# A change to a kernel

A Trainium2 kernel in raw Bass. Each change is traced through the code before it is run; then its result is given, and at the end why.

## The inputs

From the reference program:

~~~python
D_MODEL = 1024
BATCH = 1
SEQ = 512
DEPTH = 2
GRID_W = 64
CTX_LEN = 256
D_MIX = D_MODEL
D_FOURIER = D_MIX // 2
FOURIER_GROUPS = 8
FOURIER_GW = D_FOURIER // FOURIER_GROUPS
D_MLSTM = D_MIX - D_FOURIER
MLSTM_HEADS = 4
MLSTM_HD = D_MLSTM // MLSTM_HEADS
N_GATE = 4 * MLSTM_HEADS
D_IN = D_FOURIER + 2 * D_MLSTM + N_GATE
CONV_K = 3
CHUNK = 128
D_FF = 2816
N_MOD = 9
FFN_RES = 0.5
EPS = 1e-6
kernel_name = "hybrid_fourier_mlstm_macaron_dit"
_drawn_inputs = setup_inputs
def setup_inputs(seed: int = 0) -> dict:
    key = jax.random.key(seed)
    ks = jax.random.split(key, 20)
    nrm = lambda k, shape, s: jax.random.normal(k, shape, jnp.float32) * s
    forget_bias = jnp.linspace(3.0, 6.0, MLSTM_HEADS, dtype=jnp.float32)
    gb = nrm(ks[14], (DEPTH, 4, MLSTM_HEADS), 0.1)
    gb = gb + jnp.stack([jnp.zeros_like(forget_bias), forget_bias,
                         jnp.zeros_like(forget_bias), forget_bias])[None]
    return {
        "x": nrm(ks[0], (BATCH, SEQ, D_MODEL), 1.0),
        "c": nrm(ks[1], (BATCH, D_MODEL), 1.0),
        "ctx": nrm(ks[2], (BATCH, CTX_LEN, D_MODEL), 1.0),
        "c_ctx": nrm(ks[3], (D_MODEL,), 1.0),
        "w_ada": nrm(ks[4], (DEPTH, D_MODEL, N_MOD * D_MODEL), 0.5 * D_MODEL ** -0.5),
        "b_ada": nrm(ks[5], (DEPTH, N_MOD * D_MODEL), 0.02),
        "norm_w": 1.0 + nrm(ks[6], (DEPTH, 6, D_MODEL), 0.05),
        "w_ff_in": nrm(ks[7], (DEPTH, 2, D_MODEL, 2 * D_FF), D_MODEL ** -0.5),
        "w_ff_out": nrm(ks[8], (DEPTH, 2, D_FF, D_MODEL), D_FF ** -0.5),
        "w_in": nrm(ks[9], (DEPTH, D_MODEL, D_IN), D_MODEL ** -0.5),
        "w_fmix": nrm(ks[10], (DEPTH, FOURIER_GROUPS, FOURIER_GW, FOURIER_GW), FOURIER_GW ** -0.5),
        "conv_w": nrm(ks[11], (DEPTH, CONV_K, CONV_K, D_MLSTM), (CONV_K * CONV_K) ** -0.5),
        "conv_b": nrm(ks[12], (DEPTH, D_MLSTM), 0.02),
        "w_qkv": nrm(ks[13], (DEPTH, 3, MLSTM_HEADS, MLSTM_HD, MLSTM_HD), MLSTM_HD ** -0.5),
        "gate_b": gb,
        "mlstm_norm_w": 1.0 + nrm(ks[15], (DEPTH, D_MLSTM), 0.05),
        "w_out": nrm(ks[16], (DEPTH, D_MIX, D_MODEL), D_MIX ** -0.5),
    }
def setup_inputs(seed=0):
    import zlib
    import numpy as np
    out = dict(_drawn_inputs(seed))
    spreads = {}
    factors = {'conv_b': 3.072, 'mlstm_norm_w': 4.469}
    for name, (base, spread) in spreads.items():
        noise = np.random.default_rng([zlib.crc32(name.encode()), seed]).standard_normal(out[name].shape)
        drawn = base * np.exp(spread * noise) if base else spread * noise
        out[name] = __import__('jax').numpy.asarray(drawn.astype(out[name].dtype))
    for name, factor in factors.items():
        out[name] = (out[name] * factor).astype(out[name].dtype)
    return out
~~~

## The kernel

This version passes the check below. Parts that the changes do not touch are left out, as marked.

~~~python
from contextlib import ExitStack, contextmanager
import numpy as np
import concourse.bass as bass
from concourse import mybir
F32 = mybir.dt.float32
F32R = mybir.dt.float32r
BF16 = mybir.dt.bfloat16
ALU = mybir.AluOpType
ACT = mybir.ActivationFunctionType
AX_X = mybir.AxisListType.X
P = 128
D = 1024
KC = D // P
SEQ, CTX = 512, 256
TOK = SEQ + CTX
NT, NTL = TOK // P, SEQ // P
# ... lines 17 to 19 left out
HEADS, HD = 4, 128
GW = 384
GT = GW // P
# ... lines 23 to 25 left out
NEG = -1e30
START = 1
HV = HD + 1
XN = 2 * KC * TOK
# ... lines 30 to 35 left out
A_FW = A_QKVW + 12 * P
A_TRI = A_FW + 4 * P
A_DFTG = A_H + 2 * HG - 256
A_CONV = A_H + HG + 8 * GW
A_GATE = A_CONV + HEADS * TOK
A_DFT = 0
A_XAB = A_DFT + 4 * SEQ // 2 + 2 * CTX
# ... lines 43 to 51 left out
    slot = hj = y = done = proj = mix = gate = fast = 0
# ... lines 53 to 100 left out
        base = self.n
# ... lines 102 to 107 left out
def scan_k(d, t):
    return (t + 2) % NT if d == 0 else NT - 1 - t
# ... lines 110 to 114 left out
    first = sub["groups"][0]
# ... lines 116 to 121 left out
def build(nc, x_in, w_ada0, w_ada_t, c_row_in, w_ff_in, w_ff_out, w_in, w_gates, w_out, w_qkv, cvec_in, gate_b_in,
          b_col_in, nw_col_in, nw_out_in, convw_in, convb_in, hn_w_in, fmix_in, dft_l_in, dft_c_in, dft_g_in, tri_in, x_out, gate_out_rows, nm_store, out):
    ctx = ExitStack()
    with ctx:
        def sb(name, shape, dt=F32):
            return ctx.enter_context(nc.sbuf_tensor(name, shape, dt))
# ... lines 128 to 133 left out
        xn_lo = inner.enter_context(nc.sbuf_tensor("xn_lo", [P, KC, TOK], F32R))
        inner.close()
        arena = sb("arena", [P, XN + 2 * HG])
        hj_all = sb("hj_all", [P, 2, 4, GW], F32R)
# ... lines 138 to 149 left out
        ident = sb("ident", [P, P])
# ... lines 151 to 164 left out
        ps = ctx.enter_context(nc.psum_tensor("ps", [P, 8, 512], F32))
# ... lines 166 to 208 left out
        def pair_out(par0, i, a):
            dst = pair_at(par0, i)[a]
# ... lines 211 to 213 left out
        def fast_out(sub, g, f):
            if sub["final"]:
                dst = hid_w[:, f:f + 1, g * sub["wide"]:(g + 1) * sub["wide"]]
            else:
                dst = hid[:, g, f:f + 1, :]
# ... lines 219 to 236 left out
        def gate_out(sub, f, part):
            b, col, _, wd = part
# ... lines 239 to 243 left out
        mixT = hid
# ... lines 245 to 247 left out
        fmix_w = at(A_FW, 4 * P).rearrange("p (f n) -> p f n", f=4)
        dft_l = at(A_DFT, 4 * SEQ // 2).rearrange("p (t s) -> p t s", t=4)
        dft_c = at(A_DFT + 4 * SEQ // 2, 2 * CTX).rearrange("p (t s) -> p t s", t=2)
        dft_g = at(A_DFTG, 256)
        tri = at(A_TRI, 2 * P).rearrange("p (d t) -> p d t", d=2)
        xab = at(A_XAB, NT * P).rearrange("p (t n) -> p t n", t=NT)
        place = {"gate": A_GATE, "head": A_HEAD}
        def small(n, which="gate", end=A_DFTG):
            place[which] += n
            assert place[which] <= end
            return at(place[which] - n, n)
        ab = at(A_GATE, 256)
        g16 = small(NT * 16)
        g_fold = small(16)
        g_abs = small(48).rearrange("p (a h) -> p a h", h=4)
        lfs = small(64).rearrange("p (d k h) -> p d k h", d=2, k=8)
        igs = small(64).rearrange("p (d k h) -> p d k h", d=2, k=8)
        b_tok = small(64)
        r_tok = small(64)
        r_row = small(P)
        cm_row = small(P)
        m_row = small(P)
        d_row = small(P)
# ... lines 271 to 299 stand in the diff
        for name in (
            "c_in silu_one row_spread first_part x_late mod_made mod_act early_consts consts pool_consts ada0_used x_in "
            "w_raw0 w_raw1 w_hi w_lo w_used "
            "ada_raw ada_used c_row silu_row fin_mm fin_read gate_cols row_mm gate_sb gate_st silu_c "
            "silu h_done hj_hi hj_lo "
# ... lines 305 to 313 stand in the diff
        S["ada0_raw"] = [ctx.enter_context(nc.semaphore(f"s_ada0_raw{i}")) for i in range(8)]
        N_SLOTS = SUBS[-1]["slot"] + SUBS[-1]["in_slots"] + SUBS[-1]["k_slots"]
        block = ctx.enter_context(nc.Block())
        def tail_steps(sub):
            for k in range(LEAD, 2 * LEAD):
                yield k, sub["slot"] + k, k - LEAD, k % 2
# ... lines 320 to 369 left out
        def mixer_act(act, sub, split_w, first_out, late_split, load_constants):
            m, n0 = sub["mix"], sub["slot"]
            outs = head_tiles(sub)
            n_out = sum(sub["groups"])
            ctx_out = n_out == NT
# ... lines 375 to 421 left out
            nc.scalar.activation(qkv_w[:, 0].rearrange("p h e -> p (h e)"), ps[:, 6, :], ACT.Copy,
                                 scale=float(HD) ** -0.5).then_inc(S["qk_sb"], 1)
            act.wait_ge(S["g_m"], m + 1)
            nc.scalar.activation(dec0, dec0, ACT.Exp).then_inc(S["g_dec"], 1)
# ... lines 426 to 429 left out
            act.wait_ge(S["g_arg"], m + 1)
            em_v = em_arg.rearrange("p (d k h) -> p d k h", d=2, k=8)
            t_v = ps[:, 7, 0:192].rearrange("p (a d k h) -> p a d k h", a=3, d=2, k=8)
            for dst, src in ((em, em_v), (wi, t_v[:, 1]), (wst, t_v[:, 2])):
                nc.scalar.activation(dst[:, 0, 0:4, :], src[:, 0, 2:6, :], ACT.Exp)
                nc.scalar.activation(dst[:, 0, 4:6, :], src[:, 0, 0:2, :], ACT.Exp)
                ins = nc.scalar.activation(dst[:, 1, 0:6, :], src[:, 1, 5::-1, :], ACT.Exp)
# ... lines 437 to 443 stand in the diff
            split(8)
# ... lines 445 to 451 stand in the diff
                    src = ps[:, b0 + g, 0:w]
                    if a == 0:
                        to = dst[:, g * GW:g * GW + w]
                    else:
                        to = dst[:, g * GT:(g + 1) * GT, 0:HD]
                        src = src.rearrange("p (t n) -> p t n", n=P)
                    ins = nc.scalar.activation(to, src, ACT.Copy)
# ... lines 459 to 471 stand in the diff
                act.wait_ge(S["inter_mm"], md + 1)
                for t in outs[0] + outs[1]:
                    ins = nc.scalar.activation(num[:, d, t, :], ps[:, inter_bank[d] + t // GT, (t % GT) * HV:(t % GT + 1) * HV], ACT.Copy,
                                               scale=wi[:, d, t, h:h + 1])
                ins.then_inc(S["inter_rd"], 1)
            def deviation(h):
                act.wait_ge(S["hvar"], 4 * m + h + 1)
                nc.scalar.activation(den[:, 0, 0, 0:n_out], mv[:, 0:n_out, 1], ACT.Sqrt, bias=eps[:, 0:1]).then_inc(S["hstd"], 1)
            for h in range(HEADS):
                k = 4 * m + h
                if h:
                    nc.scalar.activation(warm, eps[:, 0:1], ACT.Sqrt)
# ... lines 484 to 505 stand in the diff
                    first_out(sub)
                weights(h, 1)
                weighted_inter(h, 0)
                weighted_inter(h, 1)
            deviation(HEADS - 1)
        def mixer_dve(dve, own, sub, split_w, first_out):
            m, n0, l = sub["mix"], sub["slot"], sub["l"]
            outs = head_tiles(sub)
            n_out = sum(sub["groups"])
# ... lines 515 to 519 left out
            def conv(h):
                dve.wait_ge(S["win_evac"], 12 * m + h + 1)
                src = xmT[:, h, 0:SEQ].rearrange("p (r c) -> p r c", c=64)
                dst = convT[:, h, 0:SEQ].rearrange("p (r c) -> p r c", c=64)
# ... lines 524 to 541 left out
                nc.vector.tensor_copy(acc[0:32, :, 0:GW], ps[0:32, 6:8, 0:GW]).then_inc(S["g_cp"], 1)
# ... lines 543 to 563 left out
                nc.vector.tensor_tensor(r_tok, igs.rearrange("p d k h -> p (d k h)"), ps[:, 7, 96:160], ALU.subtract).then_inc(S["g_r"], 1)
# ... lines 565 to 567 left out
                nc.vector.tensor_reduce(cols[0:64, 2:3], r_row[0:64], AX_X, ALU.max).then_inc(S["g_rmx"], 1)
# ... lines 569 to 571 left out
            def gates_m():
# ... lines 573 to 582 left out
                nc.vector.tensor_tensor(dec0, mprev0, mlast0, ALU.subtract).then_inc(S["g_m"], 1)
            def gates_rows():
                dve.wait_ge(S["g_bc"], m + 1)
                nc.vector.tensor_copy(dec, ps[:, 7, 420:484])
# ... lines 587 to 598 stand in the diff
                                               op1=ALU.subtract).then_inc(S["g_arg"], 1)
            split(2)
# ... lines 601 to 610 left out
            gates_max()
            gates_m()
# ... lines 613 to 619 stand in the diff
                if d == 0:
                    dve.wait_ge(S["qkv_sb"], 3 * (4 * m + h) + 2)
                nc.vector.tensor_tensor(wv[:, d], vtok, wst[:, d, :, h].unsqueeze(2).to_broadcast([P, NT, HV]), ALU.mult).then_inc(S["wv_sb"], 1)
            def states(h, d):
                md = 2 * (4 * m + h) + d
                if h:
                    dve.wait_ge(S["io_mm"], md - 1)
                dve.wait_ge(S["cloc_mm"], md + 1)
                for k in range(NT - 1):
                    col = scan_col(d, k, h)
# ... lines 630 to 634 left out
                ins.then_inc(S["cst_sb"], 1)
            def scores(h, d):
                md = 2 * (4 * m + h) + d
                dve.wait_ge(S["wt_sb"], md + 1)
# ... lines 639 to 645 stand in the diff
                return [(g, len(outs[g]), num[:, d, g * GT:g * GT + len(outs[g]), :]) for g in range(2)]
            def gather_intra(h, d):
                md = 2 * (4 * m + h) + d
                dve.wait_ge(S["inter_rd"], md + 1)
                dve.wait_ge(S["io_mm"], md + 1)
                for g, nt, ng in parts(d):
# ... lines 652 to 654 left out
                ins.then_inc(S["comb"], 1)
            def combine(h):
                own.wait()
                dve.wait_ge(S["comb"], 2 * (4 * m + h) + 2)
# ... lines 659 to 673 left out
            def normed(h):
# ... lines 675 to 678 left out
                ins.then_inc(S["hn"], 1)
            def mixed(h):
                dve.wait_ge(S["hnT"], 4 * m + h + 1)
                for g in range(2):
                    w = sub["groups"][g] * P
                    mg = mixT[:, g, 4 + h, 0:w]
                    b = 6 if h == HEADS - 1 else turn_out
                    ins = nc.vector.scalar_tensor_tensor(out=mg, in0=ps[:, b + g, 0:w], scalar=hn_w[:, l, h:h + 1], in1=mg,
                                                         op0=ALU.mult, op1=ALU.mult)
                ins.then_inc(S["mix_done"], 1)
# ... lines 689 to 697 stand in the diff
                values(h, 0)
                values(h, 1)
                if h:
# ... lines 701 to 710 stand in the diff
                gather_intra(h, 1)
                combine(h)
            normed(HEADS - 1)
            return mixed
        def head_out(pe, sub, h, b):
            mh = 4 * sub["mix"] + h
            n_out = sum(sub["groups"])
            gt = sub["groups"][0]
            pe.wait_ge(S["hn"], mh + 1)
            for t in range(n_out):
                ins = nc.tensor.transpose(ps[:, b + t // gt, (t % gt) * P:(t % gt + 1) * P], hsum(h)[:, t, :], ident[:])
            ins.then_inc(S["hnT"], 1)
        def mixer_pe(pe, sub, turn_late, banks_free):
            mm = nc.tensor.matmul
            m, n0 = sub["mix"], sub["slot"]
            outs = head_tiles(sub)
            n_out = sum(sub["groups"])
            ctx_out = n_out == NT
            def chunk(ch, groups):
# ... lines 730 to 742 left out
                ins.then_inc(S["lead_mm" if ch < 4 and groups == [0] else "w_used"], 1)
# ... lines 744 to 750 left out
            for ch in range(4):
                pe.wait_ge(S["lead_sb"], 4 * m + ch + 1)
                chunk(ch, [1])
            def fold_weights(h):
# ... lines 755 to 762 stand in the diff
            both = w_hi[n % 2][:, 0:KC * 32].rearrange("p (k j) -> p k j", k=KC)
            for k in range(KC):
                for i, xx in enumerate((xn_hi, xn_lo)):
                    for g in range(2):
                        ins = mm(ps[0:32, 6 + g, 0:GW], both[:, k, :], xx[:, k, g * GW:(g + 1) * GW],
                                 start=(k == 0 and i == 0), stop=(k == KC - 1 and i == 1))
            ins.then_inc(S["w_used"], 2)
            chunk(4, out_groups)
            pe.wait_ge(S["g_cp"], m + 1)
            for t in range(NT):
                ins = mm(ps[:, 7, t * 16:t * 16 + 16], acc[0:32, t // GT, (t % GT) * P:(t % GT + 1) * P], g_fold[0:32], start=True, stop=True)
            ins.then_inc(S["g_tok"], 1)
# ... lines 775 to 785 left out
            nc.tensor.transpose(ps[0:64, 7, 224:352], r_tok, ident[:]).then_inc(S["g_rT"], 1)
            chunk(7, out_groups)
            pe.wait_ge(S["g_rmx"], m + 1)
            mm(ps[0:1, 7, 352:416], cols[0:64, 2:3], ident[0:64, 0:64], start=True, stop=True).then_inc(S["g_rr"], 1)
            chunk(8, out_groups)
            pe.wait_ge(S["g_dec"], m + 1)
            mm(ps[0:64, 7, 416:417], mprev0, ones[0:1, 0:1], start=True, stop=True)
            mm(ps[0:64, 7, 417:418], mlast0, ones[0:1, 0:1], start=True, stop=True)
            mm(ps[:, 7, 420:484], ones[0:1, 0:1].to_broadcast([1, P]), dec0, start=True, stop=True).then_inc(S["g_bc"], 1)
            chunk(9, out_groups)
            chunk(10, out_groups)
            pe.wait_ge(S["g_rows"], m + 1)
# ... lines 798 to 810 stand in the diff
                        ins = mm(ps[:, b0 + g, 0:w], qkv_w[:, 0, h, :], convT[:, h, g * GW:g * GW + w], start=True, stop=True)
                    for t in range(g * GT, (g + 1) * GT) if a else ():
                        dst = ps[:, b0 + g, (t % GT) * P:(t % GT + 1) * P]
                        if a == 1:
                            ins = mm(dst, xmT[:, h, t * P:(t + 1) * P], qkv_w[:, 2, h, :], start=True, stop=True)
# ... lines 816 to 838 stand in the diff
                ins.then_inc(S["st_mm"], 1)
            def added(h, d):
                md = 2 * (4 * m + h) + d
# ... lines 842 to 849 stand in the diff
                ins.then_inc(S["cloc_mm"], 1)
# ... lines 851 to 858 stand in the diff
                             start=True, stop=True)
                ins.then_inc(S["inter_mm"], 1)
            def intra(h, d):
# ... lines 862 to 873 stand in the diff
                if h == 0:
# ... lines 875 to 900 stand in the diff
                    fold_weights(h)
# ... lines 902 to 922 stand in the diff
        @block.sync
        def _(sp):
            loop = plain_loop(sp)
            def load(n, par, src, width=SLOT, split=None):
                if not isinstance(n, int) or n >= 2:
                    sp.wait_ge(S["w_lo"], n - 1 + START)
                dst = raw[par][:, 0:width] if split is None else raw[par][:].rearrange("p (c n) -> p c n", c=split)
                sp.dma_start(dst, src).then_inc(S[f"w_raw{par}"], 16)
            def unit(count, half, u):
                l, h = divmod(half, HALVES)
                sp.wait_ge(S["ada_used"], 2 * count + START)
                src = w_ada_t[l].rearrange("(h u) p k -> u p h k", u=4)[u, :, h, :]
                sp.dma_start(acc[:].rearrange("p a n -> p (a n)"), src).then_inc(S["ada_raw"], 16)
            def first_half(i):
                src = w_ada0.rearrange("(k p) n -> p k n", p=P)[:, :, i * HB:(i + 1) * HB]
                sp.dma_start(ada0(i), src).then_inc(S["ada_first"][i], 16)
            def last_columns():
                src = w_ada0.rearrange("(k p) n -> p k n", p=P)[:, :, 3 * HB + 2 * P:4 * HB]
                sp.dma_start(ada0_part(), src).then_inc(S["ada_first"][2], 16)
            def first_units(i, units):
                for u in units:
                    sp.dma_start(ada0_t(i)[:, u, :], w_ada_t[0, 4 * i + u]).then_inc(S["ada0_raw"][4 * (i - 2) + u], 16)
# ... lines 945 to 964 stand in the diff
                sp.dma_start(dst, src).then_inc(S["early_consts"], 16)
            first_units(2, (0, 1))
# ... lines 967 to 977 left out
            for sub in SUBS:
# ... lines 979 to 1008 left out
                for g in range(len(sub["groups"])):
                    pb = (n0 + sub["in_slots"] + g * sub["k_slots"]) % 2
                    held = None
                    for s, n, par, what, st in out_steps(sub, g, loop, 0):
                        if sub["kind"] == "mix" or g or not isinstance(s, int) or s:
                            load(n, (pb + par) % 2, w[s], split=2)
                        if sub["fast"] and g == 0 and isinstance(s, int) and s == 1:
                            sp.wait_ge(S["prod"], 6 * ST * (sub["st"] + 1) - 1)
                            if sub["st"]:
                                sp.wait_ge(S["xs_out"], 16 * NT * sub["st"])
# ... lines 1019 to 1025 stand in the diff
            for p_ in range(NTL):
                sp.wait_ge(S["x_new"], SUBS[-1]["y"] + p_ + 1)
                sp.dma_start(out[p_], x[:, p_, :]).then_inc(S["out_dma"], 16)
            sp.wait_ge(S["out_dma"], 16 * NTL)
        @block.gpsimd
        def _(pool):
            nc.gpsimd.memset(ones[:, 0:1], 1.0)
            nc.gpsimd.memset(eps, EPS)
            nc.gpsimd.memset(ident[:], 0.0).then_inc(S["pool_consts"], 1)
            pool.wait_ge(S["pool_consts"], 1)
            nc.gpsimd.affine_select(out=ident[:], in_=ident[:], compare_op=ALU.not_equal, fill=1.0, base=0,
                                    pattern=[[-1, P]], channel_multiplier=1).then_inc(S["pool_consts"], 1)
            steps = Count(pool, S["fold"])
            def fold(sub, h):
# ... lines 1040 to 1069 left out
                if sum(sub["groups"]) == NT:
# ... lines 1071 to 1073 left out
                    steps.mark(nc.gpsimd.tensor_tensor(c2, cx[:, 1:P], cx[:, CTX - 1:P:-1], ALU.add))
                    steps.wait()
                    steps.mark(nc.gpsimd.tensor_tensor(cx[:, P + 1:CTX], cx[:, P - 1:0:-1], cx[:, P + 1:CTX], ALU.subtract))
                    steps.wait()
                    ins = nc.gpsimd.tensor_copy(cx[:, 1:P], c2)
# ... lines 1079 to 1084 stand in the diff
                for kh in range(2):
                    hi, lo = x_block(sub, kh, 0)
                    nc.gpsimd.tensor_tensor(t_raw(sub, kh), hi.bitcast(F32), lo.bitcast(F32), ALU.add).then_inc(S["t_x"], 1)
            def sums(sub, q, par, first=False, second=False):
                n, tq = q + (sub["slot"] + 2 * LEAD), q + ST * sub["st"]
# ... lines 1090 to 1092 left out
                if second:
                    pool.wait_ge(S["w_used"], 2 * (sub["slot"] + 2 * LEAD) + START)
# ... lines 1095 to 1105 left out
            nc.gpsimd.tensor_tensor(w_lo[0][:, 0:SLOT], raw[0][:], w_hi[0][:, 0:SLOT].bitcast(F32), ALU.subtract).then_inc(S["w_lo"], 1)
            pool.wait_ge(S["x_in"], 16 * GT)
            pool.wait_ge(S["x_late"], 16 * (NT - GT))
            for sub in SUBS:
                if sub["kind"] == "ffn":
                    par0 = sub["slot"] % 2
                    rebuild(sub)
                    sums(sub, 0, par0, first=True)
                    sums(sub, 1, 1 - par0, second=True)
                    with adds.loop(ST // 2 - 1, 4) as i:
                        for s in range(2):
                            sums(sub, i * 2 + (2 + s), (par0 + s) % 2)
# ... lines 1118 to 1123 stand in the diff
            def split_w(n, par, narrow=False):
                if isinstance(n, int) and n >= N_SLOTS:
                    return
                act.wait_ge(S[f"w_raw{par}"], n * 8 + (16 - 8 * par))
                if not isinstance(n, int) or n >= 2:
                    act.wait_ge(S["w_used"], n * 2 - 2 + START)
                dst, src = gate_weight(par)[::2] if narrow else (w_hi[par], raw[par][:])
                nc.scalar.activation(dst, src, ACT.Copy).then_inc(S["w_hi"], 1)
# ... lines 1132 to 1212 left out
            def gate_store(sub, b):
# ... lines 1214 to 1218 left out
                rows = gate_row[0:2 * KC, 0, 0:P]
# ... lines 1220 to 1426 left out
        def _(dve):
# ... lines 1428 to 1472 left out
                nc.vector.scalar_tensor_tensor(out=half, in0=half, scalar=0.5 if sub["kind"] == "ffn" else 1.0, in1=nw, op0=ALU.mult,
                                               op1=ALU.mult).then_inc(S["gate_cols"], 1)
# ... lines 1475 to 1523 left out
                n0, x0, tiles = sub["slot"], sub["xn"] - GT, tiles_of(prev)[1]
# ... lines 1525 to 1727 left out
            for sub in SUBS:
# ... lines 1729 to 1741 left out
                for g in range(len(sub["groups"])):
# ... lines 1743 to 1752 left out
                    done = 0
                    for s, n, par, what, st in out_steps(sub, g, own.loop, 0):
# ... lines 1755 to 1766 left out
                        if st is not None:
                            stage(sub, 0, st)
                            done = st + 1
# ... lines 1770 to 1777 left out
        def _(pe):
            loop = plain_loop(pe)
            mm = nc.tensor.matmul
            pe.sem_inc(S["w_used"], START)
# ... lines 1782 to 1824 left out
            def project_out(sub, g, s, n, par, q0, first, last):
# ... lines 1826 to 1836 left out
                n_tiles = sub["groups"][g]
                if last or (first and g == 1):
                    pe.wait_ge(S["hj_lo"], s * 2 + (q0 + 2))
                    for i in range(n_tiles):
                        if g == 1 and first:
                            pe.wait_ge(S["gated"], sub["y"] + i + 1)
                        for c in range(2):
                            ins = part(i, c)
                            if i == n_tiles - 1:
                                ins.then_inc(S["w_used"], 1)
                        if last and i < n_tiles - 1:
                            ins.then_inc(S["y_done"], 1)
# ... lines 1849 to 1858 stand in the diff
                pe.wait_ge(S["gate_cols"], sub["gate"] + 1)
                if sub["gate"]:
                    pe.wait_ge(S["gate_sb"], sub["gate"])
                h = 6 * sub["j"] + 4
                nc.tensor.transpose(ps[0:2 * KC, b, 0:P], vecs[:, h:h + 2].rearrange("p a c s -> p (a c s)"), ident[:]).then_inc(S["row_mm"], 1)
            def turn(xi, i, rows, b=6, before=0):
# ... lines 1865 to 1867 left out
                if rows:
                    pe.wait_ge(S["gate_sb"], rows)
# ... lines 1870 to 1905 left out
            def lead(sub):
                n0, late, p0 = sub["slot"], sub["late"], sub["proj"]
# ... lines 1908 to 1929 left out
            for sub in SUBS:
# ... lines 1931 to 1947 left out
                for g in range(len(sub["groups"])):
# ... lines 1949 to 1951 left out
                    done = 0
                    for s, n, par, what, st in out_steps(sub, g, loop, 0):
                        dyn = not isinstance(s, int)
                        project_out(sub, g, s, n, (pb + par) % 2, q0,
                                    first=(not dyn and s == 0), last=(not dyn and s == sub["k_slots"] - 1))
# ... lines 1957 to 1964 left out
                        if st is not None and not sub["final"]:
# ... lines 1966 to 1968 left out
                            done = st + 1
# ... lines 1970 to 1973 left out
def kernel(x, c, ctx, c_ctx, w_ada, b_ada, norm_w, w_ff_in, w_ff_out, w_in, w_fmix, conv_w, conv_b, w_qkv, gate_b,
# ... lines 1975 to 1988 left out
        for odd in range(2):
# ... lines 1990 to 1997 left out
    dft_g = np.zeros((P, 2 * P), np.float32)
# ... lines 1999 to 2001 left out
        dft_g[s, s] = np.cos(ag)
        dft_g[s, P + i * group:P + (i + 1) * group] = np.sin(ag)
        fmix[:, s, :, s] = np.asarray(w_fmix)[:, i::2].transpose(0, 2, 1, 3)
    tri = np.stack([np.triu(np.ones((P, P), np.float32)), np.tril(np.ones((P, P), np.float32))], 1)
    arrays = {
# ... lines 2007 to 2029 left out
        "dft_c_in": dft(CTX, np.sqrt(CTX * group)),
        "dft_g_in": dft_g,
        "tri_in": np.ascontiguousarray(tri),
    }
# ... lines 2034 to 2040 stand in the diff
    r = run_bass_kernel_spmd(nc, [arrays], core_ids=[0])
    return r.results[0]["out"].reshape(1, SEQ, D)
~~~

## The check

Each version is built for the chip and then run in the instruction-level simulator with its race detector on. The run must end, and the outputs must be finite and agree with the reference within bounds. A version can fail by a data race, a semaphore race, a deadlock, NaN or inf, wrong values, a read of memory that it has not written, or a refusal by the build. The simulator fills memory that was never written with NaN and refuses most reads of bytes that still belong to an earlier tile.

## Change 1, to the kernel above

~~~diff
--- before.py
+++ after.py
@@ -271,29 +271,26 @@
         rw_row = small(P)
         p0 = small(6 * 64)
         rmax0, btot0, m0, mprev0, mlast0, dec0 = (p0[0:1, 64 * i:64 * i + 64] for i in range(6))
-        nm_split = [hj_all[0:64, a, 0, 0:P] for a in range(2)]
-        nm_rows = xn_lo[:, KC - 1, :]
-        nm_pick = xn_lo[:, KC - 2, TOK - 8:TOK]
-        ident_r = xn_lo[:, KC - 2, 0:P]
-        mask = xn_lo[:, KC - 2, P:3 * P].rearrange("p (d t) -> p d t", d=2)
         cols = small(4)
         dec = small(64)
         em_arg = small(64)
         wi, em, wst = (small(48).rearrange("p (d t h) -> p d t h", d=2, t=NT) for _ in range(3))
         def head(n):
-            return small(n, "head", XN - 2 * TOK)
+            return small(n, "head", XN)
         qT = head(TOK)
         ktok = head(TOK).rearrange("p (t n) -> p t n", t=NT)
         vtok = head(NT * HV).rearrange("p (t n) -> p t n", t=NT)
         wv = head(2 * NT * HV).rearrange("p (d t n) -> p d t n", d=2, t=NT)
-        wt = head(2 * TOK).rearrange("p (d t n) -> p d t n", d=2, t=NT)
+        wt_all = head(4 * TOK).rearrange("p (a d t n) -> p a d t n", a=2, d=2, t=NT)
         cst = head(2 * NT * HV).rearrange("p (d k n) -> p d k n", d=2, k=NT)
         num = wv
+        def wt(h):
+            return wt_all[:, h % 2]
         bn = small(NT * 6).rearrange("p (t n) -> p t n", t=NT)
         mv = small(NT * 2).rearrange("p (t n) -> p t n", t=NT)
         warm = head(1)
         den = head(8 * NT).rearrange("p (a d t) -> p a d t", a=4, d=2)
-        inter_bank, intra_bank, max_bank, added_bank, turn_out = (4, 2), (6, 4), (6, 6), (4, 0), 2
+        inter_bank, intra_bank, added_bank, turn_out = (6, 4), (6, 0), (6, 4), 2
         def hsum(h):
             return convT[:, h, :].rearrange("p (t n) -> p t n", t=NT)
         S = {}
@@ -305,9 +302,9 @@
             "xs_out x_back t_f t_x t_hi t_lo s_add s_sum q_hi q_lo prod snap c11 c12 c22 silu11 "
             "y_sq y_done std1 x_new std2 rs2 xs xT modded xn_hi xn_done "
             "gated gate_in dft_in rows_sb rows_mm out_dma dve act_ms act_ms2 "
-            "lead_mm lead_sb win_evac mix_const g_cp g_tok g_abs g_exp g_ln g_lf g_b g_r g_rT g_rmx g_rr g_m g_dec g_bc g_rows g_T g_arg g_w nm_hi nm_lo nm_st nm_in nm_sel "
+            "lead_mm lead_sb win_evac mix_const g_cp g_tok g_abs g_exp g_ln g_lf g_b g_r g_rT g_rmx g_rr g_m g_dec g_bc g_rows g_T g_arg g_w nm_st nm_in nm_sel "
             "qk_mm qk_sb ab_mm ab_sb fold folded xab_mm xab_sb f_mm f_sb conv conv_silu "
-            "qkv_mm qkv_sb st_mm mb_mm wt_sb wv_sb cloc_mm cst_sb p_sb inter_mm inter_rd io_mm comb hvar hstd hn hnT mix_done"
+            "qkv_mm qkv_sb st_mm wt_sb wv_sb cloc_mm cst_sb p_sb inter_mm inter_rd io_mm comb hvar hstd hn hnT mix_done"
         ).split():
             S[name] = ctx.enter_context(nc.semaphore("s_" + name))
         S["ada_first"] = [ctx.enter_context(nc.semaphore(f"s_ada_first{i}")) for i in range(4)]
@@ -437,7 +434,7 @@
             ins.then_inc(S["g_w"], 1)
             def spread(h):
                 act.wait_ge(S["ab_mm"], 4 * m + h + 1)
-                nc.scalar.activation(ab, ps[:, 3, 0:256], ACT.Copy).then_inc(S["ab_sb"], 1)
+                nc.scalar.activation(ab, ps[:, 4 if h else 6, 0:256], ACT.Copy).then_inc(S["ab_sb"], 1)
             evac(10)
             spread(0)
             evac(11)
@@ -445,7 +442,7 @@
             for dst, src in ((dft_l, dft_l_in), (dft_c, dft_c_in)):
                 act.dma_start(dst, src).then_inc(S["dft_in"], 16)
             def project(h, a):
-                dst, b0 = ((qT, 6), (vtok, 2), (ktok, 4))[a]
+                dst, b0 = ((qT, 6), (vtok, 4), (ktok, 6))[a]
                 act.wait_ge(S["qkv_mm"], 3 * (4 * m + h) + a + 1)
                 for g in range(2):
                     w = (len(outs[g]) if a == 0 else GT) * P
@@ -459,13 +456,11 @@
                 ins.then_inc(S["qkv_sb"], 1)
             def weights(h, d):
                 md = 2 * (4 * m + h) + d
-                act.wait_ge(S["mb_mm"], md + 1)
-                if h:
-                    act.wait_ge(S["io_mm"], md - 1)
+                act.wait_ge(S["nm_sel"], md + 1)
                 for t in outs[0] + outs[1]:
                     col = scan_col(d, scan_k(d, t), h)
-                    ins = nc.scalar.activation(wt[:, d, t, :], ps[:, max_bank[d] + t // GT, (t % GT) * P:(t % GT + 1) * P], ACT.Exp,
-                                               bias=r_tok[:, col:col + 1])
+                    w = wt(h)[:, d, t, :]
+                    ins = nc.scalar.activation(w, w, ACT.Exp, bias=r_tok[:, col:col + 1], scale=-1.0)
                 ins.then_inc(S["wt_sb"], 1)
             def weighted_inter(h, d):
                 md = 2 * (4 * m + h) + d
@@ -484,22 +479,23 @@
                     spread(h)
                 project(h, 0)
                 act.wait_ge(S["xab_mm"], k + 1)
-                ins = nc.scalar.activation(xab[:, 0:NTL, :].rearrange("p t n -> p (t n)"), ps[:, 0, :], ACT.Copy)
+                ins = nc.scalar.activation(xab[:, 0:NTL, :].rearrange("p t n -> p (t n)"), ps[:, 2, :], ACT.Copy)
                 if ctx_out:
-                    ins = nc.scalar.activation(xab[:, NTL:NT, :].rearrange("p t n -> p (t n)"), ps[:, 1, 0:CTX], ACT.Copy)
+                    ins = nc.scalar.activation(xab[:, NTL:NT, :].rearrange("p t n -> p (t n)"), ps[:, 3, 0:CTX], ACT.Copy)
                 ins.then_inc(S["xab_sb"], 1)
                 project(h, 1)
+                if h:
+                    deviation(h - 1)
                 project(h, 2)
                 if h:
-                    deviation(h - 1)
                     nc.scalar.activation(warm, eps[:, 0:1], ACT.Exp)
                 act.wait_ge(S["f_mm"], k + 1)
                 w0 = sub["groups"][0] * P
-                turns = ps[:, 0, :].rearrange("p (a u) -> p u a", a=2)
+                turns = ps[:, 2, :].rearrange("p (a u) -> p u a", a=2)
                 for g, u0, u1 in ((0, 0, w0 // 2), (1, w0 // 2, SEQ // 2)):
                     ins = nc.scalar.activation(mixT[:, g, h, 0:2 * (u1 - u0)].rearrange("p (u a) -> p u a", a=2), turns[:, u0:u1, :], ACT.Copy)
                 if ctx_out:
-                    ins = nc.scalar.activation(mixT[:, 1, h, P:GW], ps[:, 1, 0:CTX], ACT.Copy)
+                    ins = nc.scalar.activation(mixT[:, 1, h, P:GW], ps[:, 3, 0:CTX], ACT.Copy)
                 ins.then_inc(S["f_sb"], 1)
                 weights(h, 0)
                 if h == HEADS - 1:
@@ -587,12 +583,7 @@
                 link(nc.vector.tensor_copy(cols[0:64, 0:2], ps[0:64, 7, 416:418]))
                 link(nc.vector.tensor_scalar(m_row[0:64], cm_row[0:64], cols[0:64, 0:1], None, ALU.max))
                 nc.vector.tensor_scalar(d_row[0:64], m_row[0:64], -1.0, cols[0:64, 0:1], ALU.mult, ALU.add)
-                nc.vector.tensor_scalar(nm_split[0], m_row[0:64], -1.0, None, ALU.mult).then_inc(S["nm_hi"], 1)
                 nc.vector.tensor_scalar(rw_row[0:64], r_row[0:64], cols[0:64, 1:2], None, ALU.subtract).then_inc(S["g_rows"], 1)
-            def maxima_low():
-                dve.wait_ge(S["nm_hi"], m + 1)
-                nc.vector.scalar_tensor_tensor(out=nm_split[1], in0=m_row[0:64], scalar=-1.0, in1=nm_split[0].bitcast(F32),
-                                               op0=ALU.mult, op1=ALU.subtract).then_inc(S["nm_lo"], 1)
             def gates_arg():
                 dve.wait_ge(S["g_T"], m + 1)
                 nc.vector.scalar_tensor_tensor(out=em_arg, in0=ps[:, 7, 0:64], scalar=-1.0, in1=b_tok, op0=ALU.mult,
@@ -613,7 +604,6 @@
             split(6)
             conv(3)
             gates_rows()
-            maxima_low()
             split(7)
             gates_arg()
             def values(h, d):
@@ -639,7 +629,7 @@
                 dve.wait_ge(S["st_mm"], 4 * m + h + 1)
                 for g in range(2):
                     nt = len(outs[g])
-                    wg = wt[:, d, g * GT:g * GT + nt, :].rearrange("p t n -> p (t n)")
+                    wg = wt(h)[:, d, g * GT:g * GT + nt, :].rearrange("p t n -> p (t n)")
                     ins = nc.vector.tensor_tensor(wg, wg, ps[:, g, 0:nt * P], ALU.mult)
                 ins.then_inc(S["p_sb"], 1)
             def parts(d):
@@ -689,9 +679,6 @@
             dve.wait_ge(S["w_used"], 2 * (n0 + 7) + START)
             link(nc.vector.memset(vtok[:, :, HD:HV], 1.0))
             link(nc.vector.memset(cst[:, :, 0, :], 0.0))
-            nc.vector.tensor_copy(ident_r, ident[:])
-            nc.vector.tensor_scalar(mask, tri, -1.0, -NEG, ALU.add, ALU.mult)
-            nc.vector.tensor_tensor(nm_pick, ident[:, 0:8], ident[:, 8:16], ALU.add).then_inc(S["nm_sel"], 1)
             split(8)
             dve.wait_ge(S["g_w"], m + 1)
             for h in range(HEADS):
@@ -701,10 +688,10 @@
                     normed(h - 1)
                 states(h, 0)
                 states(h, 1)
+                scores(h, 0)
+                scores(h, 1)
                 if h:
                     mixed(h - 1)
-                scores(h, 0)
-                scores(h, 1)
                 if h == HEADS - 1:
                     first_out(sub)
                 gather_intra(h, 0)
@@ -755,8 +742,9 @@
                 k = 4 * m + h
                 if h:
                     pe.wait_ge(S["inter_rd"], 2 * k)
-                mm(ps[:, 3, 0:P], dft_g[:, 0:P], fmix_w[:, h, :], start=True, stop=True)
-                mm(ps[:, 3, P:2 * P], dft_g[:, P:2 * P], fmix_w[:, h, :], start=True, stop=True).then_inc(S["ab_mm"], 1)
+                b = 4 if h else 6
+                mm(ps[:, b, 0:P], dft_g[:, 0:P], fmix_w[:, h, :], start=True, stop=True)
+                mm(ps[:, b, P:2 * P], dft_g[:, P:2 * P], fmix_w[:, h, :], start=True, stop=True).then_inc(S["ab_mm"], 1)
             out_groups = [0, 1] if ctx_out else [0]
             n = n0 + 2
             pe.wait_ge(S["w_lo"], n + 1 + START)
@@ -798,13 +786,15 @@
             for i, row in enumerate((m_row, d_row, rw_row)):
                 ins = nc.tensor.transpose(ps[:, 7, 64 * i:64 * i + 64], row[0:64], ident[0:64, 0:64])
             ins.then_inc(S["g_T"], 1)
-            pe.wait_ge(S["win_evac"], 12 * m + 10)
+            pe.wait_ge(S["qk_sb"], m + 1)
             fold_weights(0)
             chunk(11, out_groups)
             def project(h, a):
-                k, b0 = 4 * m + h, (6, 2, 4)[a]
-                if h and a != 1:
-                    pe.wait_ge(S["comb"], 2 * k - (1 if a == 0 else 0))
+                k, b0 = 4 * m + h, (6, 4, 6)[a]
+                if h and a == 0:
+                    pe.wait_ge(S["comb"], 2 * k - 1)
+                elif a == 2:
+                    pe.wait_ge(S["qkv_sb"], 3 * k + 1)
                 for g in range(2):
                     if a == 0:
                         w = len(outs[g]) * P
@@ -816,23 +806,10 @@
                         else:
                             ins = nc.tensor.transpose(dst, convT[:, h, t * P:(t + 1) * P], ident[:])
                 ins.then_inc(S["qkv_mm"], 1)
-            def maxima(h, d):
-                k, b0 = 4 * m + h, max_bank[d]
-                if d:
-                    pe.wait_ge(S["wt_sb"], 2 * k + 1)
-                elif h == 0:
-                    pe.wait_ge(S["nm_sel"], m + 1)
-                    pe.wait_ge(S["nm_in"], 96 * (m + 1))
-                for g in range(2):
-                    nt = len(outs[g])
-                    mm(ps[:, b0 + g, 0:nt * P], ident_r, mask[:, d, :].unsqueeze(1).to_broadcast([P, nt, P]), start=True, stop=False)
-                    row = d * HEADS + h
-                    ins = mm(ps[:, b0 + g, 0:nt * P], nm_pick[:, row:row + 1].to_broadcast([P, P]), nm_rows[:, g * GW:g * GW + nt * P],
-                             start=False, stop=True)
-                ins.then_inc(S["mb_mm"], 1)
             def likeness(h):
                 k = 4 * m + h
-                pe.wait_ge(S["cst_sb"], 2 * k + 2)
+                if h:
+                    pe.wait_ge(S["comb"], 2 * k)
                 for t in outs[0] + outs[1]:
                     sl = slice(t * P, (t + 1) * P)
                     ins = mm(ps[:, t // GT, (t % GT) * P:(t % GT + 1) * P], convT[:, h, sl], qT[:, sl], start=True, stop=True)
@@ -842,8 +819,6 @@
                 pe.wait_ge(S["wv_sb"], md + 1)
                 if d == 0:
                     pe.wait_ge(S["qkv_sb"], 3 * (4 * m + h) + 3)
-                else:
-                    pe.wait_ge(S["f_sb"], 4 * m + h + 1)
                 for k in range(NT - 1):
                     t = scan_t(d, k)
                     ins = mm(ps[:, added_bank[d] + k // 3, (k % 3) * HV:(k % 3 + 1) * HV], ktok[:, t, :], wv[:, d, t, :], start=True, stop=True)
@@ -851,8 +826,6 @@
             def inter(h, d):
                 md = 2 * (4 * m + h) + d
                 pe.wait_ge(S["cst_sb"], md + 1)
-                if d and h:
-                    pe.wait_ge(S["mix_done"], 4 * m + h)
                 for t in outs[0] + outs[1]:
                     g, i = t // GT, t % GT
                     ins = mm(ps[:, inter_bank[d] + g, i * HV:(i + 1) * HV], qT[:, t * P:(t + 1) * P], cst[:, d, scan_k(d, t), :],
@@ -862,12 +835,10 @@
                 md = 2 * (4 * m + h) + d
                 pe.wait_ge(S["p_sb"], md + 1)
                 if d == 0:
-                    pe.wait_ge(S["wt_sb"], md + 2)
-                else:
-                    pe.wait_ge(S["inter_rd"], md)
+                    pe.wait_ge(S["inter_rd"], md + 1)
                 for t in outs[0] + outs[1]:
                     g, i = t // GT, t % GT
-                    ins = mm(ps[:, intra_bank[d] + g, i * HV:(i + 1) * HV], wt[:, d, t, :], vtok[:, t, :], start=True, stop=True)
+                    ins = mm(ps[:, intra_bank[d] + g, i * HV:(i + 1) * HV], wt(h)[:, d, t, :], vtok[:, t, :], start=True, stop=True)
                 ins.then_inc(S["io_mm"], 1)
             def dft(h):
                 pe.wait_ge(S["xab_sb"], 4 * m + h + 1)
@@ -875,26 +846,24 @@
                     pe.wait_ge(S["dft_in"], 32 * (m + 1))
                 for t in range(NTL):
                     odd = t // 2
-                    ins = mm(ps[:, 0, odd * CTX:(odd + 1) * CTX], xab[:, t, :], dft_l[:, t, :], start=(t % 2 == 0), stop=(t % 2 == 1))
+                    ins = mm(ps[:, 2, odd * CTX:(odd + 1) * CTX], xab[:, t, :], dft_l[:, t, :], start=(t % 2 == 0), stop=(t % 2 == 1))
                 if ctx_out:
                     for t in range(2):
-                        ins = mm(ps[:, 1, 0:CTX], xab[:, NTL + t, :], dft_c[:, t, :], start=(t == 0), stop=(t == 1))
+                        ins = mm(ps[:, 3, 0:CTX], xab[:, NTL + t, :], dft_c[:, t, :], start=(t == 0), stop=(t == 1))
                 ins.then_inc(S["f_mm"], 1)
             gt = sub["groups"][0]
             def transform(h):
                 pe.wait_ge(S["ab_sb"], 4 * m + h + 1)
                 pe.wait_ge(S["folded"], 4 * m + h + 1)
-                if h:
-                    pe.wait_ge(S["p_sb"], 2 * (4 * m + h))
                 def tile(t):
                     return mixT[:, t // gt, h, (t % gt) * P:(t % gt + 1) * P]
-                for b, t0, nt in ((0, 0, NTL), (1, NTL, NT - NTL))[:2 if ctx_out else 1]:
+                for b, t0, nt in ((2, 0, NTL), (3, NTL, NT - NTL))[:2 if ctx_out else 1]:
                     for i in range(nt):
                         mm(ps[:, b, i * P:(i + 1) * P], tile(t0 + i), ab[:, i % 2 * P:(i % 2 + 1) * P], start=True, stop=True)
                     ins = mm(ps[0:1, b, P:2 * P], tile(t0 + 1)[:, 0:1], ab[:, 0:P], start=True, stop=True)
                 ins.then_inc(S["xab_mm"], 1)
             pe.wait_ge(S["g_w"], m + 1)
-            pe.wait_ge(S["qk_sb"], m + 1)
+            pe.wait_ge(S["ab_sb"], 4 * m + 1)
             for h in range(HEADS):
                 k = 4 * m + h
                 if h:
@@ -902,21 +871,18 @@
                 pe.wait_ge(S["conv_silu"], k + 1)
                 project(h, 0)
                 if h == 0:
-                    pe.wait_ge(S["win_evac"], 12 * m + 11)
+                    pe.wait_ge(S["win_evac"], 12 * m + 12)
                 transform(h)
-                if h == 0:
-                    pe.wait_ge(S["win_evac"], 12 * m + 12)
                 project(h, 1)
                 project(h, 2)
                 dft(h)
                 added(h, 0)
-                maxima(h, 0)
                 added(h, 1)
+                likeness(h)
+                inter(h, 0)
                 if h:
+                    pe.wait_ge(S["f_sb"], k + 1)
                     head_out(pe, sub, h - 1, turn_out)
-                inter(h, 0)
-                maxima(h, 1)
-                likeness(h)
                 inter(h, 1)
                 intra(h, 0)
                 intra(h, 1)
@@ -945,20 +911,21 @@
             def load_x(tiles, name):
                 for t in tiles:
                     sp.dma_start(x[:, t, :], x_in[t]).then_inc(S[name], 16)
-            def maxima_rows(sub):
+            def maxima_store(sub):
                 m = sub["mix"]
-                sp.wait_ge(S["nm_hi"], m + 1)
-                sp.wait_ge(S["nm_lo"], m + 1)
-                sp.dma_start(nm_store.rearrange("a r n -> r a n"), hj_all[0:64, :, 0, 0:P].bitcast(F32)).then_inc(S["nm_st"], 16)
-                sp.wait_ge(S["nm_st"], 16 * (m + 1))
-                sp.wait_ge(S["w_used"], 2 * (sub["slot"] + 7) + START)
-                for a in range(2):
-                    rows = nm_store[a].rearrange("(d k h) n -> d h k n", d=2, h=HEADS)
-                    for d, k0, k1, t0 in ((0, 2, 6, 0), (0, 0, 2, 4), (1, 0, 6, 0)):
-                        src = rows[d, :, k0:k1, :] if d == 0 else rows[d, :, k1 - 1::-1, :]
-                        p0 = 8 * a + 4 * d
-                        dst = xn_lo[p0:p0 + 4, KC - 1, t0 * P:(t0 + k1 - k0) * P].bitcast(F32).rearrange("p (k n) -> p k n", n=P)
-                        sp.dma_start(dst, src).then_inc(S["nm_in"], 16)
+                sp.wait_ge(S["g_rows"], m + 1)
+                for d in range(2):
+                    for t in range(NT):
+                        p0 = d * 32 + 4 * scan_k(d, t)
+                        sp.dma_start(nm_store[:, d, t, :], m_row[p0:p0 + 4]).then_inc(S["nm_st"], 16)
+            def maxima_load(sub, h):
+                k, n_out = 4 * sub["mix"] + h, sum(sub["groups"])
+                if h == 0:
+                    sp.wait_ge(S["nm_st"], 16 * 2 * NT * (sub["mix"] + 1))
+                    sp.wait_ge(S["w_used"], 2 * (sub["slot"] + 7) + START)
+                elif h > 1:
+                    sp.wait_ge(S["io_mm"], 2 * (k - 1))
+                sp.dma_start(wt(h)[:, :, 0:n_out, :], nm_store[h:h + 1, :, 0:n_out, :].to_broadcast([P, 2, n_out, P])).then_inc(S["nm_in"], 16)
             sp.dma_start(cvec[:], cvec_in).then_inc(S["c_in"], 16)
             first_half(0)
             for dst, src in ((b_col[:], b_col_in), (nw_col[:], nw_col_in)):
@@ -1019,7 +986,12 @@
                             for t in range(NT):
                                 sp.dma_start(x[:, t, :], (x_out if sub["st"] else x_in)[t]).then_inc(S["x_back"], 16)
                         if sub["kind"] == "mix" and g == 0 and s == 1:
-                            maxima_rows(sub)
+                            maxima_store(sub)
+                            maxima_load(sub, 0)
+                            maxima_load(sub, 1)
+                        if sub["kind"] == "mix" and g == 0 and s == 2:
+                            maxima_load(sub, 2)
+                            maxima_load(sub, 3)
                         if held is not None:
                             unit(*held)
                         held = what
@@ -1079,6 +1051,13 @@
                 steps.mark(ins)
                 steps.wait()
                 pool.sem_inc(S["folded"], 1)
+            def select(sub, h):
+                n_out = sum(sub["groups"])
+                pool.wait_ge(S["nm_in"], 16 * (HEADS * sub["mix"] + h + 1))
+                for d in range(2):
+                    w = wt(h)[:, d, 0:n_out, :]
+                    nc.gpsimd.affine_select(out=w, in_=w, compare_op=ALU.is_ge, fill=-NEG, base=0, pattern=[[0, n_out], [1 - 2 * d, P]],
+                                            channel_multiplier=2 * d - 1).then_inc(S["nm_sel"], 1)
             adds = Count(pool, S["s_add"])
             def rebuild(sub):
                 pool.wait_ge(S["xn_done"], sub["xn"])
@@ -1118,6 +1097,8 @@
                 if sub["kind"] == "mix":
                     for h in range(HEADS):
                         fold(sub, h)
+                    for h in range(HEADS):
+                        select(sub, h)
         @block.scalar
         def _(act):
             loop = plain_loop(act)
@@ -1849,10 +1830,11 @@
                     return
                 for c in range(2):
                     pe.wait_ge(S["hj_lo"], s * 2 + (q0 + c + 1))
-                    for i in range(n_tiles):
-                        if sub["kind"] == "mix" and first and c == 0 and i:
-                            done = 2 * HEADS * (sub["mix"] + 1)
-                            pe.wait_ge(S["inter_rd" if i == 1 else "comb"], done)
+                    opening = sub["kind"] == "mix" and first and c == 0
+                    for i in ((1, 2, 0) if n_tiles == 3 else (1, 0)) if opening else range(n_tiles):
+                        if opening:
+                            heads = HEADS * (sub["mix"] + 1)
+                            pe.wait_ge(S[("comb", "mix_done", "inter_rd")[i]], (2 * heads, heads - 1, 2 * heads)[i])
                         ins = part(i, c)
                     ins.then_inc(S["w_used"], 1)
             def gate_rows(sub, b):
@@ -2034,7 +2016,7 @@
     nc = bacc.Bacc("TRN2", target_bir_lowering=False, num_devices=1, dynamic_dma_scratch_size=256)
     args = {k: nc.dram_tensor(k, a.shape, mybir.dt.from_np(a.dtype), kind="ExternalInput").ap() for k, a in arrays.items()}
     args["gate_out_rows"] = nc.dram_tensor("gate_out_rows", (2 * KC, P), F32, kind="Internal").ap()
-    args["nm_store"] = nc.dram_tensor("nm_store", (2, 64, P), F32, kind="Internal").ap()
+    args["nm_store"] = nc.dram_tensor("nm_store", (HEADS, 2, NT, P), F32, kind="Internal").ap()
     args["x_out"] = nc.dram_tensor("x_out", (NT, P, D), F32, kind="Internal").ap()
     args["out"] = nc.dram_tensor("out", (NTL, P, D), F32, kind="ExternalOutput").ap()
     build(nc, **args)
~~~

### Trace

1. Hunks in order.
- Allocation: removes `nm_split`, `nm_rows`, `nm_pick`, `ident_r` and `mask`. `wt` becomes `wt_all` with two head parities, the head limit goes from `XN - 2 * TOK` to `XN`, and the PSUM bank tuples change.
- Semaphores: `nm_hi`, `nm_lo` and `mb_mm` go.
- ScalarE: `spread` reads bank 6 or 4, `project` banks change, `weights` works in place on `wt(h)` after `nm_sel`, the transform and DFT reads move to banks 2 and 3, and `deviation` moves earlier.
- VectorE: the maxima split and mask setup go, `scores` uses `wt(h)`, and `mixed` moves after `scores`.
- TensorE: `fold_weights`, `project`, `likeness`, `inter`, `intra`, `dft` and `transform` get new banks and waits; `maxima` goes.
- SP: `maxima_store` and `maxima_load` replace `maxima_rows`, touching `nm_store`, `nm_st` and `nm_in`.
- GpSimd: new `select` after all folds. `project_out` opens in a new tile order. `nm_store` becomes (4, 2, 6, 128).

2. Space. Does the larger `wt_all` fit? It takes 4·768 words in place of 2·768, which is 1536 more. The limit rises by 2·TOK = 1536. The previous assertion held with both 1536 lower, so `assert place[which] <= end` still holds.

3. Values. Row order in `m_row` is d·32 + k·4 + h. `p0 = d * 32 + 4 * scan_k(d, t)` gives, for d=0, t=0: k=2, rows 8..11; t=4: k=0, rows 0..3; for d=1, t=0: k=5, rows 52..55. These match the removed slices (k 2..5 to t 0..3, k 0..1 to t 4..5, reversed for d=1).
The exponent is now `-1.0 * w + r_tok`, so r − m is kept. The select keeps j − p ≥ 0 for d=0 and p − j ≥ 0 for d=1, matching triu and tril. The fill `-NEG` = 1e30 gives exp(−1e30) = 0. The values agree.

4. Store side. `sp.wait_ge(S["g_rows"], m + 1)` follows the VectorE instruction after the linked `m_row` write. Twelve stores raise `nm_st` by 192 per mixer. `sp.wait_ge(S["nm_st"], 16 * 2 * NT * (sub["mix"] + 1))` asks 192 or 384, the total of everything issued. No later store can supply a missing part, so DRAM is complete before the first load.

5. Load side, buffer reuse. Head 0 waits for `w_used` at slot+7, the same gate that protects the memsets of `vtok` and `cst` over the old xn area; head 1 is issued behind it on SP. Head 2 waits `io_mm` ≥ 2(4m+1), both intra products of head 0; head 3 waits 2(4m+2), head 1. Those are the last readers of each parity of `wt_all`, so buffer reuse is ordered.

6. Load side, completion. Which loads can be in flight together? At s == 1 the code issues `maxima_load(sub, 0)` and at once `maxima_load(sub, 1)`. For h == 1 neither the `h == 0` nor the `h > 1` branch waits. Both raise the one semaphore by `.then_inc(S["nm_in"], 16)`.
The reader waits `pool.wait_ge(S["nm_in"], 16 * (HEADS * sub["mix"] + h + 1))`. For m=0, h=0 that is 16, while loads 0 and 1 can together bring up to 32.
The Trainium skill's DMA page says that up to 16 engines finish independently, each posting +1, and that with two DMAs in flight on one semaphore such a threshold can pass before the first has landed. With 15 parts of load 0 and one part of load 1 the value is 16, and `select(sub, 0)` would read partitions of `wt(0)` still unwritten.

7. Does anything else order load 0 before load 1? Both are on SP, but the same page says completion is not FIFO per issuing engine. Between the calls there is no `wait_ge(S["nm_in"], ...)`. The wait of `select(0)` is thus met by different increments.
The passing code had waited `96 * (m + 1)`, the full total of its six loads, and it gives the separately awaited `ada0_raw` units a semaphore each. The new code awaits a prefix of a shared count.
Head 1's wait for 32 equals the total issued before load 2, which needs head 0's intra and hence `nm_sel`, but not head 1. Load 2 can start once head 0 is done while load 1 is still unfinished, so that wait is exposed too. Head 2 waits for 48 while load 3 needs only head 1 complete, so load 3 can overlap load 2 likewise. Only head 3's 64 is a full total. The suspicion stands.

8. Select. `affine_select` is on SBUF in place, with pattern [[0, n_out], [±1, 128]], so no PSUM operand reaches GpSimd. It raises `nm_sel` once per d, so counts are 2(4m+h)+d+1, matching `act.wait_ge(S["nm_sel"], md + 1)`.

9. PSUM banks, head 0. `fold_weights(0)` writes bank 6 after `qk_sb`, whose instruction read bank 6. `project(0, 0)` writes banks 6 and 7 after `g_w` and `ab_sb`. `transform` in banks 2 and 3 follows `win_evac` 12. `project(0, 2)` rewrites 6 and 7 after `qkv_sb` 3k+1, the copy of qT. `added(h, 0)` in 6 and `added(h, 1)` in 4 follow `qkv_sb` 3k+3. `inter` waits `cst_sb` for its own d. `intra(h, 0)` in 6 waits `inter_rd` md+1; `intra(h, 1)` in 0 waits `p_sb` 2k+2, after both scores have read banks 0 and 1.

10. Later heads. `project(h, 0)` waits `comb` 2k−1, the read of bank 6; on VectorE that gather also follows `mixed(h-2)`, which read banks 2 and 3, so `transform(h)` is behind it. `fold_weights(h)` waits `inter_rd` 2k for bank 4. `likeness(h)` waits `comb` 2k for banks 0 and 1. `head_out` into 2 waits `f_sb` k+1. Opening `project_out` pairs tile 0 with `comb`, 1 with `mix_done` 4(m+1)−1 and 2 with `inter_rd`, consistent with banks 0–1, 2–3 and 4–5 if `part` uses two banks per tile; that helper is left out.

11. Deadlock. SP at s == 2 waits for heads 0 and 1, which need only loads 0 and 1, issued at s == 1. The last weight splits before the heads are `split(7)` and `split(8)`, whose slots appear to be loaded by then. `deviation(h-1)` depends on `combine(h-1)`, already issued on VectorE. The body of `out_steps` is left out, so s reaching a plain 2 is not checked; the unguarded `s == 1` test for mixers suggests plain integers.

12. Weighing. Values, space, banks and reuse close. The fault is the shared `nm_in` count: on the first mixer, `select(0)` waits for 16 with loads 0 and 1 both able to supply it. This is structural, met before any head's weights are used. The forecast is that the race detector stops on this semaphore; the remaining chance of a pass is that it treats same-queue loads as ordered.

Verdict before the run: it fails with a semaphore race (chance of passing: 22 in 100).

### Result

The version failed with a semaphore race.

~~~text
SemaphoreRace: Pool (I-1066) waits for semaphore $191 s_nm_in >= 16, which can be met by SP (I-305) (incremented it to 16) and also by SP (I-306) (incremented it to 32): on hardware the wait may pass after either.
~~~

## Trying a fix

Steps 6 and 7 found it: Pool's wait for `s_nm_in` >= 16 is `select(sub, 0)`, and SP's I-305 and I-306 are the loads of heads 0 and 1. Each half of `wt_all` needs its own semaphore, which also cures the waits for 32 and 48.

~~~diff
--- before.py
+++ after.py
@@ -303,5 +303,5 @@
             "y_sq y_done std1 x_new std2 rs2 xs xT modded xn_hi xn_done "
             "gated gate_in dft_in rows_sb rows_mm out_dma dve act_ms act_ms2 "
-            "lead_mm lead_sb win_evac mix_const g_cp g_tok g_abs g_exp g_ln g_lf g_b g_r g_rT g_rmx g_rr g_m g_dec g_bc g_rows g_T g_arg g_w nm_st nm_in nm_sel "
+            "lead_mm lead_sb win_evac mix_const g_cp g_tok g_abs g_exp g_ln g_lf g_b g_r g_rT g_rmx g_rr g_m g_dec g_bc g_rows g_T g_arg g_w nm_st nm_in0 nm_in1 nm_sel "
             "qk_mm qk_sb ab_mm ab_sb fold folded xab_mm xab_sb f_mm f_sb conv conv_silu "
             "qkv_mm qkv_sb st_mm wt_sb wv_sb cloc_mm cst_sb p_sb inter_mm inter_rd io_mm comb hvar hstd hn hnT mix_done"
@@ -926,5 +926,5 @@
                 elif h > 1:
                     sp.wait_ge(S["io_mm"], 2 * (k - 1))
-                sp.dma_start(wt(h)[:, :, 0:n_out, :], nm_store[h:h + 1, :, 0:n_out, :].to_broadcast([P, 2, n_out, P])).then_inc(S["nm_in"], 16)
+                sp.dma_start(wt(h)[:, :, 0:n_out, :], nm_store[h:h + 1, :, 0:n_out, :].to_broadcast([P, 2, n_out, P])).then_inc(S[f"nm_in{h % 2}"], 16)
             sp.dma_start(cvec[:], cvec_in).then_inc(S["c_in"], 16)
             first_half(0)
@@ -1054,5 +1054,5 @@
             def select(sub, h):
                 n_out = sum(sub["groups"])
-                pool.wait_ge(S["nm_in"], 16 * (HEADS * sub["mix"] + h + 1))
+                pool.wait_ge(S[f"nm_in{h % 2}"], 16 * (HEADS // 2 * sub["mix"] + h // 2 + 1))
                 for d in range(2):
                     w = wt(h)[:, d, 0:n_out, :]
~~~

Each semaphore gets two loads per mixer, so the waits ask 16 and 32, then 48 and 64. The next load of a parity waits for `io_mm` or for the next mixer's rows, both behind the earlier `select`, so its increment comes after that wait. One semaphore more is fewer than the three removed. The main risk is a fault in the new banks or in left-out slots that this race hid. Chance of passing: 82 in 100.

The patched version passed the check.

The pass confirms that one semaphore per half of `wt_all` satisfies the race detector and that the values stay right; the patched version was not run on a chip. This cures the fault: each wait now counts only loads of its own half, and the next load of that half is ordered after the wait. The loads of heads 0 and 1 may still overlap, and no part of the change is given up, at the price of one more semaphore.

## Why change 1 failed

The deciding rule is on the Trainium skill's DMA page: the engines that carry a DMA finish independently, and two DMAs in flight on one semaphore can fill a count before the first has landed. Before the change, the wait `96 * (m + 1)` asked for the full total of all loads issued so far, six per mixer, so no later load could stand in for a missing part.

A chip could be harmed too: `select` could process bytes not yet landed, and the late DMA could then overwrite its result. That outcome is not run.

The trace in hindsight. Step 6 decided it, and step 7 excluded queue order as protection. Step 7's further exposures, head 1's wait for 32 beside load 2 and head 2's wait for 48 beside load 3, follow from the code, but the message names neither. The patched version has neither, since the next load of each parity within a mixer waits for the `io_mm` of the head before it on that buffer. Its pass supports the closures on values, banks and deadlock in the simulator only. Step 10 rested on the left-out `part` helper for tile banks, and step 11 on the unseen body of `out_steps` and on weight slots that "appear to be loaded by then".

To carry over. When a change splits one awaited batch of DMAs into loads awaited singly, check for each wait whether a load that it does not count, on the same semaphore, can raise it while that wait is pending and a load that it does count is unfinished. A later load is safe when it is ordered after the wait, and also when it is ordered after the completion of the loads that the wait counts. One semaphore per in-flight buffer suffices when reloading that buffer waits for its consumer.
